# A change to a kernel

A Trainium2 kernel in Tile for eight cores. Each change is traced through the code before it is run; then its result is given, and at the end why.

## The inputs

From the reference program:

~~~python
D_MODEL = 1024
BATCH = 1
SEQ = 256
DEPTH = 2
M_HEADS = 4
M_HEAD_DIM = 128
M_WIDTH = M_HEADS * M_HEAD_DIM
M_CHUNK = 128
CONV_WIDTH = 4
A_HEADS = 8
A_HEAD_DIM = 64
A_WIDTH = A_HEADS * A_HEAD_DIM
MOBA_BLOCK = 256
MOBA_TOPK = 3
Q_CHUNK = 16
REL_BUCKETS = 32
REL_MAX_DIST = 1024
D_FF_DENSE = 2816
N_EXPERTS = 8
TOP_K = 2
D_FF_EXPERT = 3584
N_DENSE = (DEPTH + 1) // 2
N_MOE = DEPTH // 2
EPS = 1e-6
IN_SIZES = (M_WIDTH, M_WIDTH, M_WIDTH, M_WIDTH, M_HEADS, M_HEADS, A_WIDTH, A_WIDTH, A_WIDTH, D_MODEL, D_MODEL)
IN_WIDTH = sum(IN_SIZES)
kernel_name = 'hybrid_mlstm_moba_moe_block'
_drawn_inputs = setup_float32
def setup_float32(seed: int = 0) -> dict:
    key = jax.random.key(0)
    ks = jax.random.split(key, 24)
    f32 = jnp.float32
    def w(k, shape, fan_in):
        return jax.random.normal(k, shape, f32) * (fan_in ** -0.5)
    def gain(k, shape):
        return 1.0 + 0.05 * jax.random.normal(k, shape, f32)
    return {
        'x': jax.random.normal(ks[0], (BATCH, SEQ, D_MODEL), f32),
        'rel_bias': 0.1 * jax.random.normal(ks[1], (REL_BUCKETS, A_HEADS), f32),
        'mix_norm_g': gain(ks[2], (DEPTH, D_MODEL)),
        'w_in': w(ks[3], (DEPTH, D_MODEL, IN_WIDTH), D_MODEL),
        'conv_w': w(ks[4], (DEPTH, CONV_WIDTH, 2 * M_WIDTH), CONV_WIDTH),
        'conv_b': 0.02 * jax.random.normal(ks[5], (DEPTH, 2 * M_WIDTH), f32),
        'igate_b': 0.1 * jax.random.normal(ks[6], (DEPTH, M_HEADS), f32),
        'fgate_b': 3.0 + 3.0 * jax.random.uniform(ks[7], (DEPTH, M_HEADS), f32),
        'mlstm_norm_g': gain(ks[8], (DEPTH, M_WIDTH)),
        'q_norm_g': gain(ks[9], (DEPTH, A_HEAD_DIM)),
        'k_norm_g': gain(ks[10], (DEPTH, A_HEAD_DIM)),
        'w_branch_a': w(ks[11], (DEPTH, M_WIDTH, D_MODEL), M_WIDTH),
        'w_branch_b': w(ks[12], (DEPTH, A_WIDTH, D_MODEL), A_WIDTH),
        'w_out': w(ks[13], (DEPTH, D_MODEL, D_MODEL), D_MODEL),
        'ffn_norm_g': gain(ks[14], (DEPTH, D_MODEL)),
        'dense_w_gate': w(ks[15], (N_DENSE, D_MODEL, D_FF_DENSE), D_MODEL),
        'dense_w_up': w(ks[16], (N_DENSE, D_MODEL, D_FF_DENSE), D_MODEL),
        'dense_w_down': w(ks[17], (N_DENSE, D_FF_DENSE, D_MODEL), D_FF_DENSE),
        'router_w': w(ks[18], (N_MOE, D_MODEL, N_EXPERTS), D_MODEL),
        'expert_w_gate': w(ks[19], (N_MOE, N_EXPERTS, D_MODEL, D_FF_EXPERT), D_MODEL),
        'expert_w_up': w(ks[20], (N_MOE, N_EXPERTS, D_MODEL, D_FF_EXPERT), D_MODEL),
        'expert_w_down': w(ks[21], (N_MOE, N_EXPERTS, D_FF_EXPERT, D_MODEL), D_FF_EXPERT),
    }
def setup_float32(seed=0):
    import zlib
    import numpy as np
    out = dict(_drawn_inputs(seed))
    spreads = {}
    factors = {'igate_b': 64.0, 'q_norm_g': 4.535, 'k_norm_g': 3.655}
    for name, (base, spread) in spreads.items():
        noise = np.random.default_rng([zlib.crc32(name.encode()), seed]).standard_normal(out[name].shape)
        drawn = base * np.exp(spread * noise) if base else spread * noise
        out[name] = jnp.asarray(drawn.astype(out[name].dtype))
    for name, factor in factors.items():
        out[name] = (out[name] * factor).astype(out[name].dtype)
    return out
def setup_inputs():
    return {k: jnp.asarray(v).astype(jnp.bfloat16) for k, v in setup_float32(0).items()}
~~~

## The kernel

This version passes the check below. Parts that the changes do not touch are left out, as marked.

~~~python
import math
import ml_dtypes
import numpy as np
import concourse.bass as bass
from concourse import mybir
BF = mybir.dt.bfloat16
F32 = mybir.dt.float32
I32 = mybir.dt.int32
U16 = mybir.dt.uint16
ALU = mybir.AluOpType
AF = mybir.ActivationFunctionType
AX = mybir.AxisListType
GROUPS = [list(range(8))]
EPS = 1e-6
CAP = 128
FE = 1792
DBG = None
def input_shard_spec():
    c8 = ("core_a", "core_b", "hbm")
    return {
        "rel_bias": (None, c8),
        "w_branch_a": (None, None, c8),
# ... lines 23 to 45 left out
def kernel(tc, ins, outs):
# ... lines 47 to 49 left out
    SYNC = mybir.DependencyInfo(mybir.DependencyClass.Sync, mybir.DependencyReason.DATA)
# ... lines 51 to 53 left out
    NSYNC = mybir.DependencyInfo(mybir.DependencyClass.NoSync, mybir.DependencyReason.DATA)
    gate = [None]
    def wload(dst, src):
        i = nc.sync.dma_start(out=dst, in_=src)
        if gate[0] is not None:
            tc.add_manual_dep(i.ins, gate[0].ins.name, SYNC, reason="load window")
            gate[0] = None
        return i
# ... lines 62 to 64 left out
    EN = mybir.EngineType
    order = tc.manual_schedule(engines={EN.PE, EN.Activation, EN.DVE, EN.SP})
    with wp_cm as wp, ap_cm as ap, pp_cm as pp, order:
        def at(name, shape, dt=F32, tag=None, bufs=1):
            return ap.tile(shape, dt, name=name, tag=tag or name, bufs=bufs)
        def ps(name, shape, dt=F32, tag="m", bufs=4):
            return pp.tile(shape, dt, name=name, tag=tag, bufs=bufs)
        win_a, win_b, win_st, wab, wout = [], [], [], [], []
        for l, (o1, o2) in enumerate(((0, 16384), (37888, 54272))):
            win_a.append(wp.tile([128, 8, 194], BF, name=f"wina{l}", offset=o1))
            win_b.append(wp.tile([128, 8, 256], BF, name=f"winb{l}", offset=o1 + 3104))
            win_st.append(wp.tile([128, 4, 8, 128], BF, name=f"wst{l}", offset=o1 + 7200))
            wab.append(wp.tile([128, 8, 128], BF, name=f"wab{l}", offset=o2))
            wout.append(wp.tile([128, 8, 128], BF, name=f"wout{l}", offset=o2 + 2048))
        wfg = wp.tile([128, 8, 352], BF, name="wfg", offset=20480)
        wfu = wp.tile([128, 8, 352], BF, name="wfu", offset=20480 + 5632)
        wfd = wp.tile([128, 3, 1024], BF, name="wfd", offset=20480 + 11264)
        xt = wp.tile([128, 2, 1024], BF, name="xt", offset=58368 + 4 * 16384)
        hb = wp.tile([128, 2, 1024], BF, name="hb", offset=58368 + 4 * 16384 + 4096)
        hT = wp.tile([128, 8, 256], BF, name="hT", offset=58368 + 4 * 16384 + 8192)
# ... lines 85 to 89 left out
        def load_a(l, part):
            wi = ins["w_in"][l].rearrange("(c p) f -> p c f", p=128)
            t = win_a[l]
            if part == 0:
                wload(t[:, :, 2:66], wi[:, :, bass.ds(2056 + pid * 64, 64)])
                wload(t[:, :, 66:130], wi[:, :, bass.ds(2568 + pid * 64, 64)])
            else:
                for g, base in ((0, 2048), (1, 2052)):
                    wload(t[:, :, g:1 + g], wi[:, :, bass.ds(base + pid // 2, 1)])
                wload(t[:, :, 130:194], wi[:, :, bass.ds(3080 + pid * 64, 64)])
        def load_st(l, t):
            wi = ins["w_in"][l].rearrange("(c p) f -> p c f", p=128)
            wload(win_st[l][:, t], wi[:, :, bass.ds((hd, hd + 512, 3592 + pid * 128, 4616 + pid * 128)[t], 128)])
        def load_b(l):
            wi = ins["w_in"][l].rearrange("(c p) f -> p c f", p=128)
            for i, c0 in enumerate((1024 + pid * 64, 1024 + oth, 1536 + pid * 64, 1536 + oth)):
                wload(win_b[l][:, :, i * 64:(i + 1) * 64], wi[:, :, bass.ds(c0, 64)])
        def load_branch(l):
            wload(wab[l][0:64], ins["w_branch_a"][l].rearrange("(r p) f -> p r f", p=64))
            wload(wab[l][64:128], ins["w_branch_b"][l].rearrange("(r p) f -> p r f", p=64))
            wload(wout[l][:], ins["w_out"][l].rearrange("(r p) f -> p r f", p=128))
# ... lines 111 to 124 left out
        def preload(func):
            nc.scalar.activation(out=junk[:], in_=onesf[:, 0:1], func=func)
# ... lines 127 to 129 left out
        U = at("U", [128, 128])
        nc.gpsimd.affine_select(out=U[:], in_=onesf[:], pattern=[[1, 128]], compare_op=ALU.is_ge, fill=0.0, base=0, channel_multiplier=-1)
        ident = at("ident", [128, 128], BF)
# ... lines 133 to 135 left out
        dgc = at("dgc", [128, 2, 2, 5, 128], BF)
# ... lines 137 to 162 left out
        def rsqrt_pow(o, i, n):
            nc.gpsimd.tensor_tensor(out=o, in0=i, in1=mhalf[:, 0:n], op=ALU.pow)
        def exchange(dst, src, pattern, kind):
            with tc.collective(replica_groups=GROUPS, shared_outs=[dst], sems=1) as cc:
                (recv,) = cc.sems
                inc = cc.remote_dma_broadcast_einops(dst, src, remote_sem=recv, **{kind: pattern})
                cc.wait_inc(recv, inc, acquire=[dst])
        def allgather(name, src, F, dt=BF):
            dst = at(name, [128, 8, F], dt, tag="ex", bufs=2)
            exchange(dst[:], src, "R p f -> S p R f", "repeat")
            return dst
# ... lines 174 to 177 left out
        hlo = wp.tile([128, 8, 256], BF, name="hlo", offset=58368 + 5 * 16384)
        ss0 = at("ss0", [128, 2])
        nc.scalar.activation(out=hb[:, 0, :], in_=xt[:, 0, :], func=AF.Square, accum_out=ss0[:, 0:1])
        def warm(n, w=None):
            if w is None:
                w = ps("warm", [128, 512])[:]
            for _ in range(n):
                nc.tensor.matmul(w, lhsT=ident[:], rhs=zer[:].to_broadcast([128, 512]), start=True, stop=True)
# ... lines 186 to 189 left out
        scr = nc.dram_tensor("bias_scr", [128 * 384], BF, kind="Internal")
# ... lines 191 to 233 left out
        def conv_diags(l, part=None):
            for t in range(2):
                for w in range(5):
                    j = 4 + 8 * t + 4 * l + w if w < 4 else 2 * t + l
                    if part is not None and part != (5 * t + w < 4):
                        continue
                    if part == 0:
                        nc.scalar.activation(out=dgc[:, l, t, w, :], in_=ident[:], func=AF.Copy, scale=cc_[:, j:j + 1])
                        continue
                    nc.vector.tensor_scalar(out=dgc[:, l, t, w, :], in0=ident[:], scalar1=cc_[:, j:j + 1], scalar2=None, op0=ALU.mult)
# ... lines 244 to 247 left out
        cf = at("cf", [128, 25])
        gqf = at("gqf", [64, 2])
        def params():
            rp = ps("rp", [128, 25], BF)
            nc.tensor.transpose(rp[:], Rr[:], ident[0:25, 0:25])
            nc.vector.tensor_copy(cf[:], rp[:])
            nc.vector.tensor_scalar(out=gqf[:], in0=cf[0:64, 21:23], scalar1=0.125, scalar2=None, op0=ALU.mult)
        maskp = at("maskp", [128, 128])
        nc.gpsimd.tensor_scalar(out=maskp[:], in0=U[:], scalar1=-1e30, scalar2=1e30, op0=ALU.mult, op1=ALU.add)
        iota1 = at("iota1", [128, 128], BF)
        nc.gpsimd.iota(iota1[:], pattern=[[1, 128]], base=1, channel_multiplier=0, allow_small_or_imprecise_dtypes=True)
        def bcast_cols(name, cols):
            dg = at(name + "d", [128, 2, 128], F32, tag="Mm")
            for h in range(2):
                nc.vector.tensor_scalar(out=dg[:, h, :], in0=identf[:], scalar1=cols[:, h:h + 1], scalar2=None, op0=ALU.mult)
            p = ps(name + "p", [128, 256])
            for h in range(2):
                nc.tensor.matmul(p[:, h * 128:(h + 1) * 128], lhsT=onesf[:], rhs=dg[:, h, :], start=True, stop=True)
            return p
        def row_scales(mst):
            rc = at("rc", [128, 2], F32, bufs=2)
            rsqrt_pow(rc[:], mst[:], 2)
            return rc
        def row_bcast(rc):
            p = bcast_cols("rb", rc)
            rbc = at("rbc", [128, 256], F32, bufs=1)
            nc.scalar.copy(rbc[:], p[:])
            return rbc
# ... lines 276 to 295 left out
        def mixer(l, hsrc, mst, rc, xT, lo=None, after_e1=None, after_e2=None, after_a=None):
# ... lines 297 to 340 left out
                zp = ps(f"zp{t}", [128, 256], tag="big", bufs=2)
# ... lines 342 to 360 left out
                cp = ps(f"cp{t}", [128, 256], tag="big", bufs=2)
# ... lines 362 to 371 left out
            M = at("M", [128, 256], F32, tag="t256b")
# ... lines 373 to 384 left out
            nc.vector.tensor_tensor(out=Mm[:], in0=M[:].rearrange("p (h t) -> p h t", h=2), in1=maskp[:].unsqueeze(1).to_broadcast([128, 2, 128]), op=ALU.add)
            nc.vector.scalar_tensor_tensor(out=qk2[:, 1, :], in0=th[1][:], scalar=1.0, in1=cps_[1][:], op0=ALU.add, op1=ALU.mult)
            wT = at("wTt", [128, 384], F32, tag="wT")
            nc.scalar.activation(out=wT[:, 128:256], in_=M[:, 128:256], func=AF.Exp, scale=-1.0, bias=uc[:, 0:1])
            nc.scalar.activation(out=qkT[:, 0, :], in_=qkp[:, 0, :], func=AF.Copy, scale=gqf[:, l:l + 1])
            nc.vector.tensor_scalar(out=qkT[:, 1, :], in0=qkp[:, 1, :], scalar1=cf[0:64, 23 + l:24 + l], scalar2=None, op0=ALU.mult)
            nc.scalar.activation(out=wT[:, 0:128], in_=Mm[:, 0, :], func=AF.Exp, scale=-1.0, bias=uc[:, 0:1])
            nc.scalar.activation(out=wT[:, 256:384], in_=Mm[:, 1, :], func=AF.Exp, scale=-1.0, bias=uc[:, 1:2])
            pb = ps("pb", [128, 2, 512], tag="tg", bufs=1)
            for k in range(4):
                nc.tensor.matmul(pb[:, 0, 0:256], lhsT=hsrc(k)[:, 0:128], rhs=wb[:, k, :], start=(k == 0), stop=False)
# ... lines 396 to 404 left out
            nc.tensor.matmul(lp[:, 0:128], lhsT=qkT[:, 0, 0:128], rhs=qkT[:, 1, 0:128], start=True, stop=False)
            nc.tensor.matmul(lp[:, 0:128], lhsT=ident[:], rhs=Bm[:, 128:256], start=False, stop=True)
            nc.tensor.matmul(lp[:, 128:384], lhsT=qkT[:, 0, 128:256], rhs=qkT[:, 1, :], start=True, stop=False)
            nc.tensor.matmul(lp[:, 128:384], lhsT=ident[:], rhs=Bm[:], start=False, stop=True)
            vaug = at("vaug", [128, 2, 129], BF)
            so = at("so", [128, 2, 128], F32)
            nc.vector.memset(vaug[:, :, 128:129], 1.0)
            rch = at("rch", [128, 2])
            nc.vector.tensor_scalar(out=rch[:], in0=rc[:], scalar1=0.5, scalar2=None, op0=ALU.mult)
            nc.scalar.activation(out=vaug[:, 0, 0:128], in_=pb[:, 0, 0:128], func=AF.Copy, scale=rc[:, 0:1])
            for k in range(8):
                nc.tensor.matmul(pb[:, 1, 0:256], lhsT=hsrc(k)[:, 128:256], rhs=wb[:, k, :], start=(k == 0), stop=(k == 7))
# ... lines 417 to 421 left out
            P = at("P", [128, 384], BF)
            sm = at("sm", [128, 2])
            nc.scalar.activation(out=P[:, 0:128], in_=lp[:, 0:128], func=AF.Exp, bias=nmax[:, 0:1], accum_out=sm[:, 0:1])
            nc.scalar.activation(out=P[:, 128:384], in_=lp[:, 128:384], func=AF.Exp, bias=nmax[:, 1:2], accum_out=sm[:, 1:2])
            nc.scalar.activation(out=vaug[:, 1, 0:128], in_=pb[:, 1, 0:128], func=AF.Copy, scale=rc[:, 1:2])
            rsm = at("rsm", [128, 2])
            nc.vector.reciprocal(rsm[:], sm[:])
            nc.vector.tensor_scalar(out=P[:, 0:128], in0=P[:, 0:128], scalar1=rsm[:, 0:1], scalar2=None, op0=ALU.mult)
            nc.vector.tensor_scalar(out=P[:, 128:384], in0=P[:, 128:384], scalar1=rsm[:, 1:2], scalar2=None, op0=ALU.mult)
            for h in range(2):
                nc.scalar.activation(out=so[:, h, :], in_=pb[:, h, 128:256], func=AF.Tanh, scale=rch[:, h:h + 1])
            npn = ps("npn", [128, 2, 129])
            nc.tensor.matmul(npn[:, 0, :], lhsT=pT[:, 0:128], rhs=vaug[:, 0, :], start=True, stop=True)
# ... lines 435 to 437 left out
            for b in range(3):
                nc.tensor.transpose(ptp[:, b * 128:(b + 1) * 128], P[:, b * 128:(b + 1) * 128], ident[:])
            gp = [ps(f"gp{t}", [128, 256], tag="big", bufs=2) for t in range(2)]
            def gmm(t, ks):
                for k in ks:
                    nc.tensor.matmul(gp[t][:], lhsT=st[:, 2 + t, k, :], rhs=hsrc(k), start=(k == 0), stop=(k == 7))
            gmm(0, range(3))
            warm(1)
            mt = at("mt", [128, 2])
            nc.vector.tensor_add(mt[:], Fc[:], mp[:])
            emt = at("emt", [128, 2])
            nc.scalar.activation(out=emt[:], in_=mt[:], func=AF.Exp, scale=-1.0)
            w2 = at("w2", [128, 2, 128], F32, tag="t256a")
            nc.vector.scalar_tensor_tensor(out=w2[:], in0=so[:], scalar=1.0, in1=npn[:, :, 0:128], op0=ALU.add, op1=ALU.mult)
            ssh = at("ssh", [128, 2])
            hsq = at("hsq", [128, 2, 128], F32, tag="t256b")
            nc.scalar.activation(out=hsq[:, 0, :], in_=w2[:, 0, :], func=AF.Square, accum_out=ssh[:, 0:1])
            nc.vector.scalar_tensor_tensor(out=hsq[:, 1, :], in0=w2[:, 1, :], scalar=1.0, in1=w2[:, 1, :], op0=ALU.mult, op1=ALU.mult, accum_out=ssh[:, 1:2])
            PT = at("PT", [128, 384], BF)
# ... lines 457 to 461 left out
            gmm(0, range(3, 8))
            warm(2)
            den = at("den", [128, 2])
            nc.vector.tensor_tensor(out=den[:], in0=npn[:, :, 128], in1=emt[:], op=ALU.max)
            nc.vector.scalar_tensor_tensor(out=den[:], in0=npn[:, :, 128], scalar=-1.0, in1=den[:], op0=ALU.mult, op1=ALU.max)
            nc.vector.scalar_tensor_tensor(out=den[:], in0=den[:], scalar=4.0 * EPS, in1=den[:], op0=ALU.mult, op1=ALU.mult)
            msh = at("msh", [128, 2])
            nc.vector.scalar_tensor_tensor(out=msh[:], in0=ssh[:], scalar=1.0 / 128, in1=den[:], op0=ALU.mult, op1=ALU.add)
            rsh = at("rsh", [128, 2])
            rsqrt_pow(rsh[:], msh[:], 2)
            nc.scalar.copy(mine[64:128, :], op[64:128, :])
            ha = at("ha", [128, 2, 64], F32)
            for h in range(2):
                nc.vector.tensor_scalar(out=ha[:, h, :], in0=w2[:, h, 0:64], scalar1=rsh[:, h:h + 1], scalar2=None, op0=ALU.mult)
            htp = ps("htp", [64, 256])
            for h in range(2):
                nc.tensor.transpose(htp[:, h * 128:(h + 1) * 128], ha[:, h, :], identf[:])
            gate[0] = nc.vector.tensor_scalar(out=mine[0:64, :], in0=htp[:], scalar1=cf[0:64, 19 + l:20 + l], scalar2=None, op0=ALU.mult)
            dbg(f"mine{l}", mine[:])
            ev = allgather("ev1", mine[:], 256)
            sg = at("sg", [128, 2, 256], F32)
            for t in range(2):
                if t:
                    gmm(1, range(8))
                nc.vector.tensor_tensor(out=sg[:, t, :], in0=gp[t][:], in1=rbc[:], op=ALU.mult)
                nc.scalar.activation(out=sg[:, t, :], in_=sg[:, t, :], func=AF.Tanh, scale=0.5)
                nc.gpsimd.tensor_scalar(out=sg[:, t, :], in0=sg[:, t, :], scalar1=0.5, scalar2=0.5, op0=ALU.mult, op1=ALU.add)
            if after_e1:
                after_e1()
            warm(4)
            yab = ps("yab", [128, 2, 512], tag="tg", bufs=1)
            ya, yb = yab[:, 0, 0:256], yab[:, 1, 0:256]
            for r in range(8):
# ... lines 495 to 503 left out
            ev = allgather("ev2", ym[:], 256)
            warm(8)
            if after_e2:
                after_e2()
# ... lines 508 to 512 left out
            dbg(f"xmix{l}", xn[:])
            return xn
        def reduce_parts(recv, tag="m"):
            p = ps("rsum", [128, 256])
            for r in range(8):
                nc.tensor.matmul(p[:], lhsT=ident[:], rhs=recv[:, r, :], start=(r == 0), stop=(r == 7))
            return p
        xT = at("xT", [128, 256], F32, bufs=2)
        gu_off = [58368 + 16384 * g for g in range(5)] + [0, 16384]
        dn_off = [37888, 46080, 140288, 148480, 58368, 66560, 74752]
        def plain(dst, src):
            nc.sync.dma_start(out=dst, in_=src)
        def gu_half(t, g, q, ld):
            for s, nm in enumerate(("expert_w_gate", "expert_w_up")):
                c0 = 0
                while c0 < 512:
                    e, col = divmod(g * 512 + c0, FE)
                    n = min(512 - c0, FE - col)
                    ld(t[:, s, 4 * q:4 * q + 4, c0:c0 + n], ins[nm][0, e].rearrange("(c p) f -> p c f", p=128)[:, 4 * q:4 * q + 4, col:col + n])
                    c0 += n
        def load_gu(g, ld=None):
            t = wp.tile([128, 2, 8, 512], BF, name=f"gu{g}", offset=gu_off[g])
            for q in range(2):
                gu_half(t, g, q, ld or wload)
            return t
        def load_dn(g, ld=None):
            ld = ld or wload
            t = wp.tile([128, 4, 1024], BF, name=f"dn{g}", offset=dn_off[g])
            for q in range(2):
                e, r0 = divmod(g * 512 + q * 256, FE)
                ld(t[:, 2 * q:2 * q + 2, :], ins["expert_w_down"][0, e][r0:r0 + 256, :].rearrange("(c p) f -> p c f", p=128))
            return t
        gu_t, d_t = [], []
        halves = {}
        def half_gu(g, q):
            if q == 0:
                halves[g] = wp.tile([128, 2, 8, 512], BF, name=f"gu{g}", offset=gu_off[g])
            gu_half(halves[g], g, q, wload)
            if q:
                gu_t.append(halves[g])
        half_gu(0, 0)
        def own_x():
            xtp = ps("xtp", [128, 256], BF)
            for h in range(2):
                nc.tensor.transpose(xtp[:, h * 128:(h + 1) * 128], xs[:, h, :], ident[:])
            nc.vector.tensor_copy(xT[:], xtp[:])
        def w1():
            own_x()
            half_gu(0, 1)
        rw = at("rw", [128, 8])
        def w2():
            half_gu(1, 0)
            conv_diags(1)
            nc.vector.tensor_copy(rw[:], rwb[:])
        def w3():
            load_a(1, 0)
            load_a(1, 1)
            load_st(1, 0)
            load_st(1, 1)
            load_b(1)
            load_st(1, 2)
            load_st(1, 3)
# ... lines 575 to 577 left out
        def ffn_mm(f):
            M_ = 128 if f < 2 else 96
            g = ps("gu", [128, 256], tag="big", bufs=2)
            u = ps("u", [128, 256])
            for o, w in ((g, wfg), (u, wfu)):
                for k in range(8):
                    nc.tensor.matmul(o[0:M_], lhsT=w[:, k, f * 128:f * 128 + M_], rhs=ev[:, k, 0:256].bitcast(BF), start=(k == 0), stop=(k == 7))
            return g, u
        def ffn_gs(f, g):
            M_ = 128 if f < 2 else 96
            gs = at("gs", [128, 256], F32, tag=("t256a", "thq", "wT")[f])
            nc.vector.tensor_tensor(out=gs[0:M_], in0=g[0:M_], in1=rbc[0:M_], op=ALU.mult)
            th = at("thf", [128, 256], F32, tag=("t256b", "xb", "t256b")[f])
            nc.scalar.activation(out=th[0:M_], in_=gs[0:M_], func=AF.Tanh, scale=0.5)
            return gs, th
        def ffn_sc(f, gs):
            M_ = 128 if f < 2 else 96
            us = at("us", [128, 256], F32, tag=("Mm", "qkn", "Mm")[f])
            nc.vector.scalar_tensor_tensor(out=us[0:M_], in0=gs[0:M_], scalar=0.5, in1=rbc[0:M_], op0=ALU.mult, op1=ALU.mult)
            return us
        def ffn_us(f, u, us):
            M_ = 128 if f < 2 else 96
            nc.vector.tensor_tensor(out=us[0:M_], in0=u[0:M_], in1=us[0:M_], op=ALU.mult)
        def ffn_out(f, th, us):
            M_ = 128 if f < 2 else 96
            nc.vector.scalar_tensor_tensor(out=acts[0:M_, f, :], in0=th[0:M_], scalar=1.0, in1=us[0:M_], op0=ALU.add, op1=ALU.mult)
        g0, u0 = ffn_mm(0)
        rbc = row_bcast(rc)
# ... lines 606 to 618 left out
        ffn_out(2, th2, us2)
        a2 = at("a2", [128, 8, 256], BF, tag="a2")
        dps = {}
        def dp_mm(d, fs):
            if d not in dps:
                dps[d] = ps("dpt", [128, 256], tag="tg", bufs=1) if d == 3 else ps("dp", [128, 256])
            for f in fs:
                M_ = 128 if f < 2 else 96
                nc.tensor.matmul(dps[d][:], lhsT=wfd[0:M_, f, d * 128:(d + 1) * 128], rhs=acts[0:M_, f, :], start=(f == 0), stop=(f == 2))
        for d in range(4):
            dp_mm(d, (0, 1))
        for d in range(8):
            dp_mm(d, (2,) if d < 4 else (0, 1, 2))
            if d % 2:
                gate[0] = nc.scalar.activation(out=a2[:, d, :], in_=dps[d][:], func=AF.Copy)
            else:
                nc.vector.tensor_copy(a2[:, d, :], dps[d][:])
        rv = at("rv", [128, 8, 256], BF, tag="ex", bufs=2)
        exchange(rv[:], a2[:], "R P S F -> S P R F", "rearrange")
        load_branch(1)
        warm(8)
        p = reduce_parts(rv)
        warm(4)
        x2n = at("xT", [128, 256], F32, bufs=2)
        nc.vector.tensor_add(x2n[:], x1[:], p[:])
        dbg("xffn", x2n[:])
        def w5():
            half_gu(1, 1)
            gu_t.extend(load_gu(g) for g in (2, 3))
            half_gu(4, 0)
        def w6():
            half_gu(4, 1)
        def w7():
            half_gu(5, 0)
# ... lines 653 to 655 left out
        NL = 9
# ... lines 657 to 659 left out
        xgf = at("xgf", [128, 256], F32, tag="t256b")
        nc.vector.tensor_scalar(out=xgf[:], in0=x3[:], scalar1=cf[:, 18:19], scalar2=None, op0=ALU.mult)
        tp3 = ps("tp3", [128, 2, 128])
        for h in range(2):
            nc.tensor.transpose(tp3[:, h, :], x3[:, h * 128:(h + 1) * 128], identf[:])
        lgp = ps("lgp", [128, 2, NL])
        for h in range(2):
            nc.tensor.matmul(lgp[:, h, 0:8], lhsT=xgf[:, h * 128:(h + 1) * 128], rhs=rw[:], start=True, stop=True)
            nc.tensor.matmul(lgp[:, h, 8:9], lhsT=sq[:, h * 128:(h + 1) * 128], rhs=onesb[:, 0:1], start=True, stop=True)
        nc.scalar.copy(mm[:, 0:256].bitcast(BF), tp3[:].rearrange("p h d -> p (h d)"))
        gate[0] = nc.vector.tensor_copy(mm[:, 256:256 + 4 * NL].bitcast(F32), lgp[:].rearrange("p h e -> p (h e)"))
        em = wp.tile([128, 8, 256 + 4 * NL], U16, name="evM", offset=32768)
        exchange(em[:], mm[:], "R p f -> S p R f", "repeat")
        warm(9)
        half_gu(5, 1)
        gu_t.append(load_gu(6))
        d_t.extend(load_dn(g) for g in range(4))
        def gu_banks():
            return [ps(f"gum{i}", [128, 2, CAP], tag="big", bufs=2) for i in range(2)] + [ps(f"gum{i}", [128, 2, CAP]) for i in (2, 3)]
        def xp_banks():
            return [ps(f"xp{q}", [128, 4, CAP]) for q in range(2)]
        def xp_third():
            return ps("xp2", [128, 2, CAP], tag="tg", bufs=1)
        gumt0, xps0 = gu_banks(), xp_banks()
        for g in gumt0:
            nc.vector.memset(g[:], 0.0)
        Ub = at("Ub", [128, 128], BF)
# ... lines 687 to 689 left out
        ls = at("ls", [128, 2, NL])
        nc.vector.tensor_reduce(out=ls[:].rearrange("p h e -> p (h e)"), in_=em[:, :, 256:256 + 4 * NL].bitcast(F32).rearrange("p r e -> p e r"), axis=AX.X, op=ALU.add)
        msm = at("msm", [128, 2])
        nc.vector.tensor_scalar(out=msm[:], in0=ls[:, :, 8], scalar1=1.0 / 1024, scalar2=EPS, op0=ALU.mult, op1=ALU.add)
        rm = at("rm", [128, 2])
        rsqrt_pow(rm[:], msm[:], 2)
# ... lines 696 to 698 left out
        lo_ = at("lo_", [128, 2, 2, 8])
        nc.vector.tensor_tensor(out=lo_[:], in0=ls[:, :, 0:8].unsqueeze(2).to_broadcast([128, 2, 2, 8]), in1=ohe[:].unsqueeze(1).to_broadcast([128, 2, 2, 8]), op=ALU.mult)
        own_ = at("own", [128, 2, 2])
        nc.vector.tensor_reduce(out=own_[:], in_=lo_[:], axis=AX.X, op=ALU.add)
        own = own_[:]
        sel = selx[:, 2:6].rearrange("p (h e) -> p h e", h=2)
        nc.vector.tensor_tensor(out=sel, in0=own, in1=mx[:, :, 1:2].to_broadcast([128, 2, 2]), op=ALU.is_ge)
        cps = ps("cps", [128, 8], tag="tg", bufs=1)
        nc.tensor.matmul(cps[:, 0:4], lhsT=Ub[:], rhs=selx[:, 2:6], start=True, stop=False)
        nc.tensor.matmul(cps[:, 0:4], lhsT=onesb[:, 0:128], rhs=selx[:, 0:4], start=False, stop=True)
        nc.tensor.matmul(cps[:, 4:8], lhsT=onesb[:, 0:128], rhs=selx[:, 2:6], start=True, stop=True)
        warm(4, xps0[1][:].rearrange("p a b -> p (a b)"))
        dd = at("dd", [128, 2, 3])
        nc.vector.tensor_tensor(out=dd[:, :, 0:2], in0=own, in1=mx[:, :, 0:1].to_broadcast([128, 2, 2]), op=ALU.subtract)
        nc.vector.tensor_tensor(out=dd[:, :, 2], in0=mx[:, :, 1], in1=mx[:, :, 0], op=ALU.subtract)
        pos = at("pos", [128, 2, 2])
        nc.vector.tensor_tensor(out=pos[:], in0=cps[:, 0:4].rearrange("p (h e) -> p h e", h=2), in1=sel, op=ALU.mult)
        Gr = at("Gr", [128, 2, 2, CAP], BF, tag="zc")
        Gg = at("Gg", [128, 2, 2, CAP], BF, tag="qk2")
        def gather_mats(e, p_):
            for h in range(2):
                nc.vector.tensor_scalar(out=Gr[:, e, h, :], in0=iota1[:, 0:CAP], scalar1=p_[:, h, e:e + 1], scalar2=rm[:, h:h + 1], op0=ALU.is_equal, op1=ALU.mult)
        gather_mats(0, pos)
        cntf = at("cntf", [128, 2])
        nc.vector.tensor_reduce(out=cntf[:], in_=cps[:, 4:8].rearrange("p (h e) -> p e h", h=2), axis=AX.X, op=ALU.add)
        cnt = at("cnt", [128, 3], I32)
        nc.vector.tensor_scalar(out=cnt[:, 0:2], in0=cntf[:], scalar1=1.0, scalar2=float(CAP), op0=ALU.max, op1=ALU.min)
        gather_mats(1, pos)
        nc.vector.tensor_tensor(out=cnt[:, 2:3], in0=cntf[:, 0:1], in1=cntf[:, 1:2], op=ALU.max)
        dbg("lg", ls[:].rearrange("p h e -> p (h e)"))
        dbg("pos", pos[:].rearrange("p h e -> p (h e)"))
        a2 = at("a2m", [128, 8, 256], BF, tag="a2")
        gt = at("gt", [128, 2, 2])
        ddr = at("ddr", [128, 2, 3])
        nc.gpsimd.tensor_tensor(out=ddr[:], in0=dd[:], in1=rm[:].unsqueeze(2).to_broadcast([128, 2, 3]), op=ALU.mult)
        ee = at("ee", [128, 2, 3])
        nc.gpsimd.tensor_tensor(out=ee[:].rearrange("p h e -> p (h e)"), in0=ebase[:], in1=ddr[:].rearrange("p h e -> p (h e)"), op=ALU.pow)
        def gate_cols():
            gr = at("gr", [128, 2])
            nc.vector.tensor_scalar(out=gr[:], in0=ee[:, :, 2], scalar1=1.0, scalar2=None, op0=ALU.add)
            nc.vector.reciprocal(gr[:], gr[:])
            nc.vector.tensor_tensor(out=gt[:], in0=gr[:].unsqueeze(2).to_broadcast([128, 2, 2]), in1=ee[:, :, 0:2], op=ALU.mult)
        regs = []
        def load_count(e):
            nreg = nc.tensor.value_load(cnt[0:1, e:e + 1], min_val=1, max_val=CAP)
            shp = nc.tensor.shape_register(e)
            nc.tensor.move_shape([shp], [[(1, nreg)]])
            regs.append(shp)
        def expert_block(base):
            p_ = pos
            if base:
                p_ = at("pos2", [128, 2, 2])
                nc.vector.tensor_scalar(out=p_[:], in0=pos[:], scalar1=-float(base), scalar2=None, op0=ALU.add)
                for e in range(2):
                    gather_mats(e, p_)
            def dyn(e, v):
                return v if base else v.shape_from_register(regs[e])
            gumt = gu_banks() if base else gumt0
            xps = (xp_banks() if base else xps0) + [xp_third()]
            Xgs = wp.tile([128, 2, 8, CAP], BF, name="Xg", offset=54272)
            def gather(e):
                for q, (r0, n) in enumerate(((0, 4), (4, 2), (6, 2))):
                    xp = xps[q][:, 0:n, :]
                    for cc in range(n):
                        r = r0 + cc
                        for h in range(2):
                            nc.tensor.matmul(xp[:, cc, :], lhsT=em[:, r, h * 128:(h + 1) * 128].bitcast(BF), rhs=Gr[:, e, h, :], start=(h == 0), stop=(h == 1))
                    if q == 1:
                        for cc in range(n):
                            r = r0 + cc
                            nc.scalar.activation(out=Xgs[:, e, r, :], in_=xp[:, cc, :], func=AF.Copy, scale=cf[:, 8 + r:9 + r])
                    else:
                        nc.vector.tensor_tensor(out=Xgs[:, e, r0:r0 + n, :], in0=xp, in1=cf[:, 8 + r0:8 + r0 + n].unsqueeze(2).to_broadcast([128, n, CAP]), op=ALU.mult)
            gather(0)
            if not base:
                load_count(0)
                load_count(1)
            act = at("act", [128, 28, CAP], BF, tag="dgc")
            GT = at("GT", [128, 2, 256], BF)
            gts, dts = list(gu_t), list(d_t)
            if base:
                gts[0], gts[1] = load_gu(0, plain), load_gu(1, plain)
            for f in range(28):
                e = f // 14
                W = gts[f // 4]
                gu = gumt[f % 4]
                for t in range(2):
                    for k in range(8):
                        nc.tensor.matmul(dyn(e, gu[:, t, :]), lhsT=W[:, t, k, (f % 4) * 128:(f % 4 + 1) * 128], rhs=dyn(e, Xgs[:, e, k, :]), start=(k == 0), stop=(k == 7))
                th = at("thm", [128, CAP], F32, tag="thm", bufs=2)
                nc.scalar.activation(out=th[:], in_=gu[:, 0, :], func=AF.Tanh, scale=0.5)
                nc.vector.scalar_tensor_tensor(out=th[:], in0=th[:], scalar=1.0, in1=gu[:, 0, :], op0=ALU.add, op1=ALU.mult)
                nc.vector.tensor_tensor(out=act[:, f, :], in0=th[:], in1=gu[:, 1, :], op=ALU.mult)
                if f == 1:
                    gather(1)
                if f == 13:
                    if not base:
                        gate_cols()
                    for e2 in range(2):
                        for h in range(2):
                            nc.vector.tensor_scalar(out=Gg[:, e2, h, :], in0=iota1[:, 0:CAP], scalar1=p_[:, h, e2:e2 + 1], scalar2=gt[:, h, e2:e2 + 1], op0=ALU.is_equal, op1=ALU.mult)
                if f == 17:
                    ggp = ps("ggp", [128, 2, 256], BF, tag="tg", bufs=1)
                    for e2 in range(2):
                        for h in range(2):
                            nc.tensor.transpose(ggp[0:CAP, e2, h * 128:(h + 1) * 128], Gg[:, e2, h, :], ident[:])
                    nc.scalar.copy(GT[0:CAP], ggp[0:CAP])
                if f == 3:
                    dts += [load_dn(4, plain), load_dn(5, plain)]
                elif f == 7:
                    dts.append(load_dn(6, plain))
            def down_t(e, half, out_, f):
                for c in range(4):
                    d = 4 * half + c
                    nc.tensor.matmul(dyn(e, out_[:, c * 128:c * 128 + CAP]), lhsT=dts[f // 4][:, f % 4, d * 128:(d + 1) * 128], rhs=dyn(e, act[:, f, :]), start=False, stop=(f % 14 == 13 and c == 3))
            def zero(out_):
                nc.tensor.matmul(out_, lhsT=ident[:], rhs=zer[:].to_broadcast([128, 512]), start=True, stop=False)
            Y = [wp.tile([128, 1024], BF, name=f"Y{e}", offset=54272 + 2048 * e) for e in range(2)]
            Yt = [[at("Yt00", [128, 512], BF, tag="t256a"), at("Yt01", [128, 512], BF, tag="Mm")], [at("Yt10", [128, 512], BF, tag="t256b")]]
            cpn = {}
            def combine(e, n):
                for h in range(2):
                    if not e:
                        cpn[n, h] = ps(f"cpn{n}{h}", [128, 2, 256])
                    nc.tensor.matmul(cpn[n, h][:].rearrange("p a b -> p (a b)"), lhsT=GT[0:CAP, e, h * 128:(h + 1) * 128], rhs=Y[e][0:CAP, n * 512:(n + 1) * 512], start=(e == 0), stop=(e == 1))
                    if e:
                        dst = a2[:].rearrange("p (q h) d -> p h q d", h=2)[:, h, 2 * n:2 * n + 2, :]
                        if base:
                            nc.vector.tensor_tensor(out=dst, in0=dst, in1=cpn[n, h][:], op=ALU.add)
                        elif h:
                            nc.scalar.copy(dst, cpn[n, h][:])
                        else:
                            nc.vector.tensor_copy(dst, cpn[n, h][:])
            def quarter(e, h, v):
                nc.tensor.matmul(cpn[1, h][:, v, :], lhsT=GT[0:CAP, e, h * 128:(h + 1) * 128], rhs=Y[e][0:CAP, 512 + 256 * v:768 + 256 * v], start=(e == 0), stop=(e == 1))
            def combine_q(v):
                for h in range(2):
                    quarter(1, h, v)
                    dst, src = a2[:, 4 + 2 * v + h, :], cpn[1, h][:, v, :]
                    if base:
                        nc.vector.tensor_tensor(out=dst, in0=dst, in1=src, op=ALU.add)
                    elif h:
                        nc.scalar.copy(dst, src)
                    else:
                        nc.vector.tensor_copy(dst, src)
            def flip(e, half, pt):
                for c in range(4):
                    nc.tensor.transpose(pt[0:CAP, half, c * 128:(c + 1) * 128], Yt[e][half][:, c * 128:c * 128 + CAP], ident[:])
                if half:
                    nc.vector.tensor_copy(Y[e][0:CAP, 512:1024], pt[0:CAP, 1, 0:512])
                else:
                    nc.scalar.copy(Y[e][0:CAP, 0:512], pt[0:CAP, 0, 0:512])
            yt0 = ps("yt0", [128, 2, 512], tag="tg", bufs=1)
            for half in range(2):
                zero(yt0[:, half, :])
            for f in range(14):
                for half in range(2):
                    down_t(0, half, yt0[:, half, :], f)
            nc.scalar.activation(out=Yt[0][0][:], in_=yt0[:, 0, :], func=AF.Copy, scale=0.5)
            nc.vector.tensor_scalar(out=Yt[0][1][:], in0=yt0[:, 1, :], scalar1=0.5, scalar2=None, op0=ALU.mult)
            yt1 = ps("yt1", [128, 512], tag="big", bufs=2)
            zero(yt1[:])
            for f in range(14, 28):
                down_t(1, 0, yt1, f)
                if f == 20:
                    pt0 = ps("pt0", [128, 2, 1024], BF, tag="tg", bufs=1)
                    flip(0, 0, pt0)
                    flip(0, 1, pt0)
                elif f == 25:
                    combine(0, 0)
                    for h in range(2):
                        cpn[1, h] = ps(f"cpn1{h}", [128, 2, 256])
                        quarter(0, h, 0)
            nc.scalar.activation(out=Yt[1][0][:], in_=yt1[:], func=AF.Copy, scale=0.5)
            for v in range(2):
                yd = ps("yd", [128, 256], tag="big", bufs=2)
                d0 = 512 + 256 * v
                for f in range(14, 28):
                    nc.tensor.matmul(yd[0:CAP, :], lhsT=act[:, f, :], rhs=dts[f // 4][:, f % 4, d0:d0 + 256], start=(f == 14), stop=(f == 27))
                    if v == 0 and f == 23:
                        pt1 = ps("pt1", [128, 2, 1024], BF, tag="tg", bufs=1)
                        flip(1, 0, pt1)
                    elif v == 1 and f == 17:
                        combine(1, 0)
                    elif v == 1 and f == 22:
                        combine_q(0)
                        for h in range(2):
                            quarter(0, h, 1)
                if v:
                    nc.scalar.activation(out=Y[1][0:CAP, d0:d0 + 256], in_=yd[0:CAP, :], func=AF.Copy, scale=0.5)
                else:
                    nc.vector.tensor_scalar(out=Y[1][0:CAP, d0:d0 + 256], in0=yd[0:CAP, :], scalar1=0.5, scalar2=None, op0=ALU.mult)
            combine_q(1)
        expert_block(0)
        cnt_r = nc.values_load(cnt[0:1, 2:3], min_val=0, max_val=256)
        with tc.If(cnt_r > CAP):
            expert_block(CAP)
        rv = at("rv2", [128, 8, 256], BF, tag="ex", bufs=2)
        warm(8)
        exchange(rv[:], a2[:], "R P S F -> S P R F", "rearrange")
        p = reduce_parts(rv)
        fin = at("fin", [128, 256], BF, tag="mine", bufs=2)
        hsel = pidv % 2
        res = em[:, bass.ds((pidv // 2) * 2, 2), bass.ds(hsel * 128, 128)].bitcast(BF)
        nc.vector.tensor_tensor(out=fin[:].rearrange("p (r d) -> p r d", r=2), in0=p[:].rearrange("p (r d) -> p r d", r=2), in1=res, op=ALU.add)
        evf = allgather("evf", fin[:], 256)
        evv = evf[:].rearrange("p (q h) d -> p h q d", h=2)
        nc.sync.dma_start(out=out[0, 0:128, :].rearrange("p (q d) -> p q d", q=4), in_=evv[:, 0])
        nc.scalar.dma_start(out=out[0, 128:256, :].rearrange("p (q d) -> p q d", q=4), in_=evv[:, 1])
~~~

## The check

Each version is built for the chip and then run in the instruction-level simulator with its race detector on. The run must end, and the outputs must be finite and agree with the reference within bounds. A version can fail by a data race, a semaphore race, a deadlock, NaN or inf, wrong values, a read of memory that it has not written, or a refusal by the build. The simulator fills memory that was never written with NaN and refuses most reads of bytes that still belong to an earlier tile. Tile gives a tile its slot at its first write; tiles of one tag take their slots in the order in which the code first writes them, while other ready work may be reordered; a deadlock over slots is found when the kernel is built. The race detector takes semaphore waits and drains, with what follows from them, as order. Queue order serves between TensorE's matmuls and transposes, except in the row-tile case below; on another engine it does not order a compute instruction's write after an earlier compute instruction's read, whatever the distance. It also counts as data races, when nothing orders them, two engines on one PSUM bank and 32-partition quadrant, reads included; two matmuls from different row tiles of one tiling mode into one bank and quadrant; and two Pool instructions in which different Q7 cores both read or both write the same 16 partitions, the cores being counted from each operand's start partition. A wait on an engine's compute instruction covers its earlier compute instructions. Most reads of SBUF or PSUM bytes last written under another tensor's name are refused, padding included.

## Change 1, to the kernel above

~~~diff
--- before.py
+++ after.py
@@ -744,40 +744,43 @@
             shp = nc.tensor.shape_register(e)
             nc.tensor.move_shape([shp], [[(1, nreg)]])
             regs.append(shp)
-        def expert_block(base):
-            p_ = pos
-            if base:
-                p_ = at("pos2", [128, 2, 2])
-                nc.vector.tensor_scalar(out=p_[:], in0=pos[:], scalar1=-float(base), scalar2=None, op0=ALU.add)
-                for e in range(2):
-                    gather_mats(e, p_)
-            def dyn(e, v):
-                return v if base else v.shape_from_register(regs[e])
-            gumt = gu_banks() if base else gumt0
-            xps = (xp_banks() if base else xps0) + [xp_third()]
-            Xgs = wp.tile([128, 2, 8, CAP], BF, name="Xg", offset=54272)
-            def gather(e):
-                for q, (r0, n) in enumerate(((0, 4), (4, 2), (6, 2))):
-                    xp = xps[q][:, 0:n, :]
+        Xgs = wp.tile([128, 2, 8, CAP], BF, name="Xg", offset=54272)
+        def gather(e, xps):
+            for q, (r0, n) in enumerate(((0, 4), (4, 2), (6, 2))):
+                xp = xps[q][:, 0:n, :]
+                for cc in range(n):
+                    r = r0 + cc
+                    for h in range(2):
+                        nc.tensor.matmul(xp[:, cc, :], lhsT=em[:, r, h * 128:(h + 1) * 128].bitcast(BF), rhs=Gr[:, e, h, :], start=(h == 0), stop=(h == 1))
+                if q == 1:
                     for cc in range(n):
                         r = r0 + cc
-                        for h in range(2):
-                            nc.tensor.matmul(xp[:, cc, :], lhsT=em[:, r, h * 128:(h + 1) * 128].bitcast(BF), rhs=Gr[:, e, h, :], start=(h == 0), stop=(h == 1))
-                    if q == 1:
-                        for cc in range(n):
-                            r = r0 + cc
-                            nc.scalar.activation(out=Xgs[:, e, r, :], in_=xp[:, cc, :], func=AF.Copy, scale=cf[:, 8 + r:9 + r])
-                    else:
-                        nc.vector.tensor_tensor(out=Xgs[:, e, r0:r0 + n, :], in0=xp, in1=cf[:, 8 + r0:8 + r0 + n].unsqueeze(2).to_broadcast([128, n, CAP]), op=ALU.mult)
-            gather(0)
-            if not base:
-                load_count(0)
-                load_count(1)
-            act = at("act", [128, 28, CAP], BF, tag="dgc")
-            GT = at("GT", [128, 2, 256], BF)
-            gts, dts = list(gu_t), list(d_t)
-            if base:
-                gts[0], gts[1] = load_gu(0, plain), load_gu(1, plain)
+                        nc.scalar.activation(out=Xgs[:, e, r, :], in_=xp[:, cc, :], func=AF.Copy, scale=cf[:, 8 + r:9 + r])
+                else:
+                    nc.vector.tensor_tensor(out=Xgs[:, e, r0:r0 + n, :], in0=xp, in1=cf[:, 8 + r0:8 + r0 + n].unsqueeze(2).to_broadcast([128, n, CAP]), op=ALU.mult)
+        act = at("act", [128, 28, CAP], BF, tag="dgc")
+        GT = at("GT", [128, 2, 256], BF)
+        dts = list(d_t)
+        Y = []
+        def scatter_mats(p_):
+            for e in range(2):
+                for h in range(2):
+                    nc.vector.tensor_scalar(out=Gg[:, e, h, :], in0=iota1[:, 0:CAP], scalar1=p_[:, h, e:e + 1], scalar2=gt[:, h, e:e + 1], op0=ALU.is_equal, op1=ALU.mult)
+        def scatter_t():
+            ggp = ps("ggp", [128, 2, 256], BF, tag="tg", bufs=1)
+            for e in range(2):
+                for h in range(2):
+                    nc.tensor.transpose(ggp[0:CAP, e, h * 128:(h + 1) * 128], Gg[:, e, h, :], ident[:])
+            nc.scalar.copy(GT[0:CAP], ggp[0:CAP])
+        def expert_block():
+            def dyn(e, v):
+                return v.shape_from_register(regs[e])
+            gumt = gumt0
+            xpb = xps0 + [xp_third()]
+            gather(0, xpb)
+            load_count(0)
+            load_count(1)
+            gts = list(gu_t)
             for f in range(28):
                 e = f // 14
                 W = gts[f // 4]
@@ -790,21 +793,14 @@
                 nc.vector.scalar_tensor_tensor(out=th[:], in0=th[:], scalar=1.0, in1=gu[:, 0, :], op0=ALU.add, op1=ALU.mult)
                 nc.vector.tensor_tensor(out=act[:, f, :], in0=th[:], in1=gu[:, 1, :], op=ALU.mult)
                 if f == 1:
-                    gather(1)
+                    gather(1, xpb)
                 if f == 13:
-                    if not base:
-                        gate_cols()
-                    for e2 in range(2):
-                        for h in range(2):
-                            nc.vector.tensor_scalar(out=Gg[:, e2, h, :], in0=iota1[:, 0:CAP], scalar1=p_[:, h, e2:e2 + 1], scalar2=gt[:, h, e2:e2 + 1], op0=ALU.is_equal, op1=ALU.mult)
+                    gate_cols()
+                    scatter_mats(pos)
                 if f == 17:
-                    ggp = ps("ggp", [128, 2, 256], BF, tag="tg", bufs=1)
-                    for e2 in range(2):
-                        for h in range(2):
-                            nc.tensor.transpose(ggp[0:CAP, e2, h * 128:(h + 1) * 128], Gg[:, e2, h, :], ident[:])
-                    nc.scalar.copy(GT[0:CAP], ggp[0:CAP])
+                    scatter_t()
                 if f == 3:
-                    dts += [load_dn(4, plain), load_dn(5, plain)]
+                    dts.extend([load_dn(4, plain), load_dn(5, plain)])
                 elif f == 7:
                     dts.append(load_dn(6, plain))
             def down_t(e, half, out_, f):
@@ -813,7 +809,7 @@
                     nc.tensor.matmul(dyn(e, out_[:, c * 128:c * 128 + CAP]), lhsT=dts[f // 4][:, f % 4, d * 128:(d + 1) * 128], rhs=dyn(e, act[:, f, :]), start=False, stop=(f % 14 == 13 and c == 3))
             def zero(out_):
                 nc.tensor.matmul(out_, lhsT=ident[:], rhs=zer[:].to_broadcast([128, 512]), start=True, stop=False)
-            Y = [wp.tile([128, 1024], BF, name=f"Y{e}", offset=54272 + 2048 * e) for e in range(2)]
+            Y[:] = [wp.tile([128, 1024], BF, name=f"Y{e}", offset=54272 + 2048 * e) for e in range(2)]
             Yt = [[at("Yt00", [128, 512], BF, tag="t256a"), at("Yt01", [128, 512], BF, tag="Mm")], [at("Yt10", [128, 512], BF, tag="t256b")]]
             cpn = {}
             def combine(e, n):
@@ -823,9 +819,7 @@
                     nc.tensor.matmul(cpn[n, h][:].rearrange("p a b -> p (a b)"), lhsT=GT[0:CAP, e, h * 128:(h + 1) * 128], rhs=Y[e][0:CAP, n * 512:(n + 1) * 512], start=(e == 0), stop=(e == 1))
                     if e:
                         dst = a2[:].rearrange("p (q h) d -> p h q d", h=2)[:, h, 2 * n:2 * n + 2, :]
-                        if base:
-                            nc.vector.tensor_tensor(out=dst, in0=dst, in1=cpn[n, h][:], op=ALU.add)
-                        elif h:
+                        if h:
                             nc.scalar.copy(dst, cpn[n, h][:])
                         else:
                             nc.vector.tensor_copy(dst, cpn[n, h][:])
@@ -835,9 +829,7 @@
                 for h in range(2):
                     quarter(1, h, v)
                     dst, src = a2[:, 4 + 2 * v + h, :], cpn[1, h][:, v, :]
-                    if base:
-                        nc.vector.tensor_tensor(out=dst, in0=dst, in1=src, op=ALU.add)
-                    elif h:
+                    if h:
                         nc.scalar.copy(dst, src)
                     else:
                         nc.vector.tensor_copy(dst, src)
@@ -889,12 +881,56 @@
                 else:
                     nc.vector.tensor_scalar(out=Y[1][0:CAP, d0:d0 + 256], in0=yd[0:CAP, :], scalar1=0.5, scalar2=None, op0=ALU.mult)
             combine_q(1)
-        expert_block(0)
+            warm(4)
+        def overflow_block():
+            p2 = at("pos2", [128, 2, 2])
+            nc.vector.tensor_scalar(out=p2[:], in0=pos[:], scalar1=-float(CAP), scalar2=None, op0=ALU.add)
+            xpo = xp_banks() + [xp_third()]
+            for e in range(2):
+                gather_mats(e, p2)
+                gather(e, xpo)
+            scatter_mats(p2)
+            scatter_t()
+            gts = [load_gu(0, plain), load_gu(1, plain)] + gu_t[2:]
+            for g in range(7):
+                for e, c0, n in ((0, 0, 256), (1, 256, 256)) if g == 3 else ((int(g > 3), 0, 512),):
+                    gu = [ps(f"go{t}", [128, 512], tag="big", bufs=2) for t in range(2)]
+                    for t in range(2):
+                        for k in range(8):
+                            nc.tensor.matmul(gu[t][0:CAP, 0:n], lhsT=Xgs[:, e, k, :], rhs=gts[g][:, t, k, c0:c0 + n], start=(k == 0), stop=(k == 7))
+                    th = at("tho", [128, 512], F32, tag="ex", bufs=2)
+                    nc.scalar.activation(out=th[0:CAP, 0:n], in_=gu[0][0:CAP, 0:n], func=AF.Tanh, scale=0.5)
+                    nc.vector.scalar_tensor_tensor(out=th[0:CAP, 0:n], in0=th[0:CAP, 0:n], scalar=1.0, in1=gu[0][0:CAP, 0:n], op0=ALU.add, op1=ALU.mult)
+                    ao = at("ao", [128, 512], BF, tag="ex", bufs=2)
+                    nc.vector.tensor_tensor(out=ao[0:CAP, 0:n], in0=th[0:CAP, 0:n], in1=gu[1][0:CAP, 0:n], op=ALU.mult)
+                    at_p = ps("aop", [128, 4, CAP], BF)
+                    f0 = 4 * g + c0 // 128
+                    for c in range(n // 128):
+                        nc.tensor.transpose(at_p[:, c, :], ao[0:CAP, c * 128:(c + 1) * 128], ident[0:CAP, 0:CAP])
+                    nc.vector.tensor_copy(act[:, f0:f0 + n // 128, :], at_p[:, 0:n // 128, :])
+                if g == 0:
+                    dts[4], dts[5] = load_dn(4, plain), load_dn(5, plain)
+                elif g == 1:
+                    dts[6] = load_dn(6, plain)
+            for e in range(2):
+                yo = ps("yo", [128, 2, 512], tag="tg", bufs=1)
+                for n in range(2):
+                    for f in range(14 * e, 14 * e + 14):
+                        nc.tensor.matmul(yo[0:CAP, n, :], lhsT=act[:, f, :], rhs=dts[f // 4][:, f % 4, n * 512:(n + 1) * 512], start=(f % 14 == 0), stop=(f % 14 == 13))
+                nc.scalar.activation(out=Y[e][0:CAP].rearrange("p (n d) -> p n d", n=2), in_=yo[0:CAP], func=AF.Copy, scale=0.5)
+            for n in range(2):
+                for h in range(2):
+                    co = ps("co", [128, 2, 256])
+                    for e in range(2):
+                        nc.tensor.matmul(co[:].rearrange("p a b -> p (a b)"), lhsT=GT[0:CAP, e, h * 128:(h + 1) * 128], rhs=Y[e][0:CAP, n * 512:(n + 1) * 512], start=(e == 0), stop=(e == 1))
+                    dst = a2[:].rearrange("p (q h) d -> p h q d", h=2)[:, h, 2 * n:2 * n + 2, :]
+                    nc.vector.tensor_tensor(out=dst, in0=dst, in1=co[:], op=ALU.add)
+        expert_block()
         cnt_r = nc.values_load(cnt[0:1, 2:3], min_val=0, max_val=256)
         with tc.If(cnt_r > CAP):
-            expert_block(CAP)
+            overflow_block()
+        warm(6)
         rv = at("rv2", [128, 8, 256], BF, tag="ex", bufs=2)
-        warm(8)
         exchange(rv[:], a2[:], "R P S F -> S P R F", "rearrange")
         p = reduce_parts(rv)
         fin = at("fin", [128, 256], BF, tag="mine", bufs=2)
~~~

### Trace

1. The hunks, in diff order.
 - `Xgs` ("Xg", offset 54272, 2·8·128·2 = 4096 B), `act`, `GT`, `dts` and `Y` move out of `expert_block`. `gather` takes its PSUM banks as an argument. `scatter_mats` and `scatter_t` are split out (Gg, tag `tg`).
 - `expert_block()` loses `base`; `dts +=` becomes `dts.extend`; `Y[:] =` fills the shared list with Y0 at 54272 and Y1 at 56320.
 - `combine` and `combine_q` lose their add branches. `warm(4)` is added at the block's end (tag `m`).
 - `overflow_block` is new: `pos2`, two `xp` banks, `xp2`, `go0`/`go1` (tag `big`), `tho`/`ao` (tag `ex`), `aop`, `yo`, `co`, and reloads of gu0, gu1, dn4, dn5, dn6.
 - `warm(6)` replaces `warm(8)` before `rv2`.

2. Name binding. `dts` and `Y` are outer lists; `dts.extend`, `dts.append`, `dts[4] =` and `Y[:] =` mutate without rebinding. In the overflow, `dts` has 4 + 2 + 1 = 7 entries and `Y` has two. `gt` is filled by `gate_cols()` at f = 13 of the unconditional block. No name is unbound.

3. Overflow shapes. Trip g = 0: e = 0, n = 512; `lhsT=Xgs[:, e, k, :]` is [128,128], rhs [128,512], output 2048 B, one bank. Trip g = 3: the expert width is 1792 and 3·512 = 1536, so 256 columns belong to each expert; `f0 = 4 * g + c0 // 128` is 12, then 14. Trip g = 6: e = 1, f0 = 24, up to 27. The 28 blocks of `act` are all written, f 0–13 for expert 0 and 14–27 for expert 1. Indexing agrees with `load_gu` and with `14 * e`.

4. Operand legality. `scalar_tensor_tensor` reads th from SBUF and gu[0] from PSUM; the next op reads th and gu[1]. Each has one PSUM tensor input, which the Trainium skill's PSUM page allows VectorE. `aop` is BF16 and receives transposes of BF16 `ao` in contiguous aligned runs of 128 elements, so every 4-byte pair is whole. `yo` is [128,2,512] F32, two banks, with one matmul per bank at a time. The Copy from `yo` is a ScalarE read.

5. Do accumulation groups in one bank spoil each other? `gather` runs h = 0 with start and h = 1 with stop for each `cc` before the next. A later start clears the bank's bits, but a finished column group only has to be read. `yo` puts n = 0 and n = 1 in different banks. Closed.

6. Arithmetic. (tanh(g/2) + 1)·g·u goes into `act`, and `Y` is scaled by 0.5: silu(g)·u through the down projection. `p2 = pos - 128` matches iota 1..128 for the overflow tokens. `dst + co` adds to `a2`. The values are those of the old second pass.

7. Slots of tags `m`, `big`, `tg`, `ex`. `warm(4)` needs an `m` slot: the four cpn tiles hold them, and cpn00 is freed by `combine(1, 0)`, whose copies come before the warm. In the overflow, `xpo` takes two `m` slots and `aop` takes the others in turn; the `xp` banks are last read by `gather(1, xpo)`. `go0`/`go1` follow `yd`, already evacuated. `xp2`, `ggp` and `yo` succeed each other in `tg`. `tho` (2048 B) and `ao` (1024 B) fit an `ex` slot of 4160 B. In each of 8 trips both are finished before the next pair. `rv2` is first written after the If. No cycle here.

8. Weight reloads. gu0 covers 58368..74752, over dn4 (58368) and dn5 (66560); gu1 covers dn6 (74752). In the overflow `load_gu(0, plain)` makes a new tile after the old dn4 and dn5 had their last read in the main down projection. After g = 0, `load_dn(4)` and `load_dn(5)` make new tiles over the new gu0, whose last read is g = 0. dn6 is likewise made after g = 1. `gu_t[2:]` avoids the old gu0 and gu1. Every tile here has a lifetime that ends before its successor's first write.

9. Does the same hold at 54272? Xg spans 54272..58368; Y0 spans 54272..56320 and Y1 56320..58368: together exactly Xg's bytes. Before, each block made its own `Xgs` and its own `Y`, so the order was Xg, Y, Xg', Y', each dead before the next.
 Now there is one Xg and one pair Y. Accesses in code order:
 - gather(0), gather(1) write Xg; the gate/up matmuls read it up to f = 27.
 - `flip(0, 0, pt0)` makes the first write of Y0.
 - the overflow's `gather(e, xpo)` writes Xg again and its gate/up loop reads it.
 - the overflow's `Y[e][0:CAP]` write and read follow.
 So the lifetime of Xg reaches into the If, and that of Y0/Y1 lies across it.

10. What does the first write of Y0 wait for? Tile gives a tile its place at its first write, and a tile's release depends on all its accessors. Y0 can have 54272 only when Xg is released, and Xg's last accessor is the overflow's matmul at g = 6. The first write, `nc.scalar.copy(Y[e][0:CAP, 0:512], ...)`, is on ScalarE, which `manual_schedule` keeps in code order. The overflow sits after it, and its Xg writes use the same ScalarE for q = 1. Also PE must pass `combine(0, 0)`, which reads Y0, before the overflow's matmuls. Thus Y0's write waits for Xg's release, which waits for instructions behind Y0's write: a cycle, independent of whether the branch is taken, since the If is traced anyway.

11. Could the offset pool tolerate it? The lines that make `wp_cm` are left out, so whether a fixed-offset tile is released by its last accessor or merely ordered by bytes is not printed. Were it by bytes only, the overflow rewrites all of Xg before reading it and all of Y before reading it, so no stale name would be read. The printed tiles elsewhere, gu0/dn4/gu0' above included, all have disjoint lifetimes and give no example of an interleaving.

12. Remaining place: `warm(6)` before `rv2` writes only its own PSUM tile; `exchange` reads `a2` after the If. Nothing wrong.

13. Weighing. The arithmetic, banks and reloads close. The one fault is the interleaved lifetime of Xg and Y0/Y1 on the same 4096 bytes, which by Tile's release rule is a slot cycle on every schedule and is met while the kernel is built. The forecast is a deadlock; the residual doubt is the unseen pool definition.

Verdict before the run: it deadlocks (chance of passing: 27 in 100).

### Result

The version deadlocked.

~~~text
concourse.bass_interp.DeadlockException: Deadlock detected!
Tile Y0_1946 (needed by I-2103, InstTensorCopy from kernel.py::842) is waiting for a slot of tag 'offset=54272 bytes=2048 bufs=1 align_bytes=32' of pool 'wpool' (bufs=1); live tiles on the bytes of that tag's free slots: Xg_1295.
If tiles on the same bytes must be live at the same time, give one of them other bytes, for example with offset= or a larger ring window.
Core 0, ins I-2104, InstMatmult from kernel.py::838 deadlocked waiting for instruction I-2103, InstTensorCopy from kernel.py::842 to complete in instruction I-2104
Core 0, ins I-2105, InstMatmult from kernel.py::838 deadlocked waiting for instruction I-2103, InstTensorCopy from kernel.py::842 to complete in instruction I-2105
Core 0, ins I-2105, InstMatmult from kernel.py::838 deadlocked waiting for instruction I-2104, InstMatmult from kernel.py::838 to start in instruction I-2105
Core 0, ins I-2106, InstMatmult from kernel.py::838 deadlocked waiting for instruction I-2104, InstMatmult from kernel.py::838 to start in instruction I-2106
Core 0, ins I-2107, InstMatmult from kernel.py::838 deadlocked waiting for instruction I-2105, InstMatmu
~~~

## Trying a fix

Steps 9 and 10 of the trace found it: line 842 is the ScalarE copy in `flip`, first write of Y0_1946 at 54272, and Xg_1295 stays live into the If. The overflow needs its own Xg and its own Y pair, as the earlier second pass had.

~~~diff
--- before.py
+++ after.py
@@ -746,5 +746,5 @@
             regs.append(shp)
         Xgs = wp.tile([128, 2, 8, CAP], BF, name="Xg", offset=54272)
-        def gather(e, xps):
+        def gather(e, xps, Xgs):
             for q, (r0, n) in enumerate(((0, 4), (4, 2), (6, 2))):
                 xp = xps[q][:, 0:n, :]
@@ -778,5 +778,5 @@
             gumt = gumt0
             xpb = xps0 + [xp_third()]
-            gather(0, xpb)
+            gather(0, xpb, Xgs)
             load_count(0)
             load_count(1)
@@ -794,5 +794,5 @@
                 nc.vector.tensor_tensor(out=act[:, f, :], in0=th[:], in1=gu[:, 1, :], op=ALU.mult)
                 if f == 1:
-                    gather(1, xpb)
+                    gather(1, xpb, Xgs)
                 if f == 13:
                     gate_cols()
@@ -887,7 +887,9 @@
             nc.vector.tensor_scalar(out=p2[:], in0=pos[:], scalar1=-float(CAP), scalar2=None, op0=ALU.add)
             xpo = xp_banks() + [xp_third()]
+            Xgs = wp.tile([128, 2, 8, CAP], BF, name="Xg", offset=54272)
+            Y[:] = [wp.tile([128, 1024], BF, name=f"Y{e}", offset=54272 + 2048 * e) for e in range(2)]
             for e in range(2):
                 gather_mats(e, p2)
-                gather(e, xpo)
+                gather(e, xpo, Xgs)
             scatter_mats(p2)
             scatter_t()
~~~

First writes at 54272 now run Xg, Y0 and Y1, second Xg, second Y pair; each tile's last use precedes its successor's first write in code order. No bytes are added. The shared `act` and `GT` overlap no new tile. The remaining risk is a fault the deadlock hid, chiefly `tho` and `ao` in the `ex` slots that remote writes also use, or the two-bank read of `yo`. Chance of passing: 84 in 100.

The patched version passed the check.

The run confirms that a second `Xg` and a second `Y` pair for the overflow remove the slot cycle, and that no fault hidden behind it fails the check; whether the run took the overflow branch is not printed, and the patched version was not run on a chip. The patch cures the fault. It gives up only the sharing of one `Xg` and one `Y` pair.

## Why change 1 failed

The rule that decides the case is Tile's release rule: a tile gives its bytes back only after all its accessors, and of overlapping tiles placed by offset each first write waits for the last use of the tiles written earlier on its bytes. Before the change, a fresh `Xgs` and `Y` per `expert_block` call kept the lifetimes one after another. With the one shared `Xgs`, the first write of Y0 waits for the overflow's uses of `Xg`, and those stand behind that write in the order of ScalarE and, through `combine(0, 0)`, of TensorE.

On a chip. The build stops while the instructions are being ordered, so no program exists and nothing reaches a chip.

The trace in hindsight. The forecast was right, and steps 9 and 10 decided it: "the lifetime of Xg reaches into the If". Step 11 rested on left-out lines, the making of `wp_cm`, and its doubt is settled: the message counts `Xg` as live on those bytes, so the fixed offsets do not let two live tiles share them. The patched version shows that the slots of steps 7 and 8 close when the kernel is built; whether its run took the overflow branch is not printed, so the banks, reloads and values of the overflow in steps 3 to 6 and 8 are not settled by it.

To carry over. When a change hoists a fixed-offset tile out of a block so that a later block shares it, list every other tile on the same bytes and check that none is first written between the hoisted tile's first and last access, and that the hoisted tile is not first written between the first and last access of one of them.
